# A change to a kernel

A Trainium2 kernel in raw Bass for eight cores. Each change is traced through the code before it is run; then its result is given, and at the end why.

## The inputs

From the reference program:

~~~python
D_MODEL = 2048
BATCH = 1
SEQ = 256
DEPTH = 1
DEC_BATCH = 8
DEC_SEQ = 4
PAST_LEN = 2048
PAGE_SIZE = 128
MIX_WIDTH = D_MODEL
N_HEADS = 8
QK_NOPE = 128
QK_ROPE = 64
QK_HEAD = QK_NOPE + QK_ROPE
V_HEAD = 128
ATTN_WIDTH = N_HEADS * V_HEAD
Q_LORA = 512
KV_LORA = 256
POOL_WIDTH = MIX_WIDTH - ATTN_WIDTH
POOL_WINDOWS = (2, 4, 8, 16)
N_POOL_GROUPS = len(POOL_WINDOWS)
POOL_GROUP = POOL_WIDTH // N_POOL_GROUPS
POOL_HIST = max(POOL_WINDOWS) - 1
IN_WIDTH = Q_LORA + KV_LORA + QK_ROPE + POOL_WIDTH
SPLITS = (Q_LORA, Q_LORA + KV_LORA, Q_LORA + KV_LORA + QK_ROPE)
D_FF = ((8 * D_MODEL + 3 * 256 - 1) // (3 * 256)) * 256
ROPE_THETA = 10000.0
EPS = 1e-6
Q_BLOCK = 128
SCALE = QK_HEAD ** -0.5
kernel_name = "hymba_mla_multiscale_pool_adaln_step"
~~~

The reference program's inputs, by name, type and shape, before any split over the cores:

~~~text
x_prompt: float32 [1, 256, 2048]
x_sample: float32 [8, 4, 2048]
cache_kv_latent: float32 [1, 160, 128, 256]
cache_k_rope: float32 [1, 160, 128, 64]
state_pool: float32 [1, 8, 15, 1024]
page_table: int32 [8, 16]
c_prompt: float32 [1, 2048]
c_sample: float32 [8, 2048]
w_mod: float32 [1, 2048, 12288]
b_mod: float32 [1, 12288]
norm1: float32 [1, 2048]
w_in: float32 [1, 2048, 1856]
q_a_norm: float32 [1, 512]
w_q_b: float32 [1, 512, 1536]
kv_a_norm: float32 [1, 256]
w_kv_b: float32 [1, 256, 2048]
q_norm_nope: float32 [1, 128]
q_norm_rope: float32 [1, 32]
k_norm_nope: float32 [1, 128]
k_norm_rope: float32 [1, 32]
w_pool: float32 [1, 4, 256, 256]
b_pool: float32 [1, 4, 256]
pool_scale: float32 [1, 1024]
w_out: float32 [1, 2048, 2048]
norm2: float32 [1, 2048]
w_gate: float32 [1, 2048, 5632]
w_up: float32 [1, 2048, 5632]
w_down: float32 [1, 5632, 2048]
~~~

## The kernel

This version passes the check below. Parts that the changes do not touch are left out, as marked.

~~~python
from contextlib import ExitStack
import numpy as np
import concourse.bass as bass
from concourse import mybir
P = 128
F32 = mybir.dt.float32
I32 = mybir.dt.int32
ALU = mybir.AluOpType
ACT = mybir.ActivationFunctionType
AX = mybir.AxisListType.X
NCORES = 8
EPS = 1e-6
ROPE_THETA = 10000.0
POOL_WINDOWS = (2, 4, 8, 16)
NEG = -1e30
SLOTS = 9
SLOT = 2048
TABLES = ("bmodT", "vecT", "gqk", "kv_gain", "cosA", "sinA", "mask", "selg", "fold")
HALF_AT = 64
class Chain:
    def __init__(self, eng, sem):
        self.eng, self.sem, self.n = eng, sem, 0
    def link(self, ins):
        ins.then_inc(self.sem, 1)
        self.n += 1
        self.eng.wait_ge(self.sem, self.n)
def hybrid_step(nc, t, o):
    KD, XC = t["xT"].shape[1:]
    D = KD * P
    T = o["y"].shape[0]
    HIST, PW = t["hist"].shape
    NT = HIST - o["hist"].shape[0]
    NO = T - NT
    TE = T + HIST
    S = XC - NT
    KVL = t["wk"].shape[1] * P
    CW = t["cache"].shape[1]
    RP = CW - KVL
    HALF = RP // 2
    NPG = t["pages"].shape[1]
    PAST = NPG * P
    QL = t["w_in"].shape[1] - PW - CW
    KQ, KL, KU = QL // P, KVL // P, PW // P
    H = t["wk"].shape[2] // P
    QKH = 3 * t["w_q_b"].shape[3] // H
    NOPE = QKH - RP
    FF = t["w_down"].shape[0]
    SCALE = float(QKH) ** -0.5
    NG = 6
    KT = S // P
    NKEY = NPG + KT + 1
    R = H * NT
    HG = P // NO
    EG = H // HG
    BLK = 512
    ZKV, ZU = QL, QL + KVL + RP
    FCH = [(c, min(1024, FF - c)) for c in range(0, FF, 1024)]
    assert KD == 16 and T <= HALF_AT and TE <= HALF_AT and KL == 2 and NOPE == P and QL == BLK and PW == 2 * BLK and D == 4 * BLK
    assert KT == 2 and EG == 2 and R == 32 and NPG == 16 and QKH * H == 3 * BLK
    with ExitStack() as ctx:
        sem = lambda name: ctx.enter_context(nc.semaphore(name))
        base = (nc.sbuf_base + 63) // 64 * 64
        top = [base]
        def region(nbytes):
            at = top[0]
            top[0] += (nbytes + 31) // 32 * 32
            assert top[0] <= nc.sbuf_usable_end, (top[0], nc.sbuf_usable_end)
            return at
        def sb(name, shape, dt=F32, at=None):
            n = int(np.prod(shape[1:])) * 4
            return nc.alloc_sbuf_tensor_at(name, shape, dt, offset=region(n) if at is None else at)
        ring = [sb(f"ring{s}", [P, SLOT]) for s in range(SLOTS)]
        RX = region(KD * XC * 4)
        RC = region(NPG * CW * 4)
        xT = sb("xT", [P, KD, XC], at=RX)
        cachetok = sb("cachetok", [P, NPG, CW], at=RC)
        RL = region(KL * PAST * 4)
        latT = sb("latT", [P, KL, PAST], at=RL)
        aT = sb("aT", [P, FF // P, HALF_AT], at=RL)
        krT = sb("krT", [RP, PAST])
        RW = region(KL * H * P * 4)
        wk = sb("wk", [P, KL, H * P], at=RW)
        ext = sb("ext", [P, PW])
        xtok = sb("xtok", [P, 2, BLK])
        RG = region(2 * 2 * XC * 4)
        xsq = [sb(f"xsq{j}", [P, 2, XC], at=RG + 2 * XC * 4 * j) for j in range(2)]
        g1tok = sb("g1tok", [P, 2, BLK], at=RG)
        RM = region(2 * BLK * 4)
        modrow = [sb(f"modrow{s}", [P, BLK], at=RM + BLK * 4 * s) for s in range(2)]
        xacc = sb("xacc", [P, 2, XC], at=RM)
        RQ = region(H * KVL * 4)
        sqk = sb("sqk", [P, H * P], at=RQ)
        wkT = sb("wkT", [P, H, KVL], at=RQ)
        modT = sb("modT", [P, 4, KD, 2])
        bgate = sb("bgate", [4, 2, BLK])
        cT = sb("cT", [P, KD, 2])
        cs = sb("cs", [P, KD, 32])
        ident = sb("ident", [P, P])
        ones = sb("ones", [P, P])
        NVEC = 2 * KD + KQ + 2 * KU
        widths = dict(zip(TABLES, (NG * KD, NVEC, 4, KVL, KT * HALF, KT * HALF, S, 4 * HALF_AT, P)))
        assert sum(widths.values()) == t["tables"].shape[1]
        tables = sb("tables", [P, t["tables"].shape[1]])
        ends = np.cumsum(list(widths.values())).tolist()
        bmodT, vecT, gqk, kvgain, cosA, sinA, mask, selg, fold = (tables[:, e - w:e] for e, w in zip(ends, widths.values()))
        cosA, sinA = (v.rearrange("p (j n) -> p j n", j=KT) for v in (cosA, sinA))
        selg = selg.rearrange("p (j n) -> p j n", j=4)
        norm1T, norm2T = vecT[:, 0:KD], vecT[:, KD:2 * KD]
        qaT = vecT[:, 2 * KD:2 * KD + KQ]
        bpoolT, pscaleT = vecT[:, 2 * KD + KQ:2 * KD + KQ + KU], vecT[:, 2 * KD + KQ + KU:NVEC]
        cosO, sinO = sb("cosO", [T, 1, HALF]), sb("sinO", [T, 1, HALF])
        newmask = sb("newmask", [R, NT])
        cpool = sb("cpool", [TE + HIST, 4, T])
        onehot = sb("onehot", [4, 4, HALF_AT])
        esel = sb("esel", [H, EG, P])
        pages = sb("pages", [P, NPG], I32)
        lane = sb("lane", [P, NPG], I32)
        idx = sb("idx", [P, NPG], I32)
        rx = sb("rx", [P, XC])
        rk = sb("rk", [P, NKEY, H])
        krs = sb("krs", [P, NKEY])
        rkexp = sb("rkexp", [P, NPG, R])
        rkexpN = sb("rkexpN", [NT, R])
        stz = sb("stz", [P, 4])
# ... lines 125 to 140 left out
        PTN = sb("PTN", [NT, R])
# ... lines 142 to 145 left out
        ss1 = sb("ss1", [P, 1])
        rn2 = sb("rn2", [P, 1])
        dn = sb("dn", [P, P])
        qtok = sb("qtok", [T, H, QKH], at=RX)
        sqq = sb("sqq", [T, H * QKH], at=RX + 6144)
        rope_t = [sb(f"rope_t{j}", [P, H, HALF], at=RX + 12288 + 1024 * j) for j in range(4)]
        sS = sb("sS", [R, PAST + NT], at=RX)
        rkBs = sb("rkBs", [P, BLK], at=RX + 8256)
        PTS = sb("PTS", [P, NPG, R], at=RX + 12352)
        dgP = sb("dgP", [P, EG, P], at=RX + 14400)
        junk = sb("junk", [P, 2, BLK], at=RX)
        assert 12288 + 4096 <= KD * XC * 4 and 14400 + EG * P * 4 <= KD * XC * 4
        sP = sb("sP", [P, EG, S], at=RW)
        rkBp = sb("rkBp", [P, EG, S], at=RW + 2048)
        PTP = sb("PTP", [P, KT, EG * P], at=RW + 4096)
        h2T = sb("h2T", [P, KD, HALF_AT], at=RC)
        sg = sb("sg", [P, BLK], at=RC + 4096)
        act_t = [sb(f"act_t{j}", [P, BLK], at=RC + 6144 + 2048 * j) for j in range(2)]
        assert 6144 + 4096 <= NPG * CW * 4
        g2tok = sb("g2tok", [P, 2, BLK], at=RW)
        pair = [ctx.enter_context(nc.psum_tensor(f"pair{i}", [P, 2, BLK], F32)) for i in range(4)]
        B = [pair[i // 2][:, i % 2, :] for i in range(8)]
        slot_full = [sem(f"slot_full{s}") for s in range(SLOTS)]
        page_full = [sem(f"page_full{j}") for j in range(NPG)]
        names = """c_loaded pages_loaded x_loaded ident_loaded wk_loaded small_loaded tile_used idx_ready ones_ready cs_zero st_ready cs_ready x_sq x_added x_turned
            xtok_ready x_ss rx_ms rx_sd x_normed cache_turned cache_T kn_done kn_sq kn_red modrow_ready mod_turned mod_out a1_ready h_dve h_act kv_ready
            z_ss z_ms z_sd cq_ready dq_ready u_ready lat_ready lat_turned latTn_ready krTn_ready rk_ms rk_sd rkexp_ready rkn_ready pool_diff dT_ready
            mixP_ready qc_turned cqT_ready qtok_ready q_roped q_sq q_ms q_sd q_normed q_turned qnT_ready qr_ready wk_turned wkT_ready qabs_done qabs_act
            qabs_dve rkT_turned rkT_ready sn_done s_done rkB_ready s_scaled mS_ready pS_ready dgS_ready pS_turned PTS_ready PTN_ready olS_done olS_ready
            sp_done rkBp_ready mP_ready pP_ready dgP_ready pP_turned PTP_ready olP_done olP_ready mixA_ready x1_ready x1_ss folded n2_ms n2_sd dn_ready
            x1_turned h2_ready silu_ready act_ready act_turned aT_ready y_ready dve_chain act_chain stored stored_h1 caches_stored""".split()
        s = {n: sem(n) for n in names}
        stream, END = [], {}
        def slot_view(n, *dims):
            v = ring[n % SLOTS][:, 0:int(np.prod(dims))]
            if len(dims) == 2:
                v = v.rearrange("p (a b) -> p a b", a=dims[0])
            return v
        def feed(src, *dims, ends=None):
            if len(src.shape) == 3:
                src = src.rearrange("p a b -> p (a b)")
            stream.append((src, dims))
            if ends:
                END[ends] = len(stream)
        rows = lambda w, k, c0, c1: w[k * P:(k + 1) * P, c0:c1]
        w_mod, w_in, w_out, w_down = t["w_mod"], t["w_in"], t["w_out"], t["w_down"]
        MOD_ORDER = (0, 1, 3, 4, 2, 5)
        WOUT_ORDER = [*range(H, KD), *range(H)]
        AT_X = 2
        MODS = (1, 1, 2, 3) + (2, 3) * 5 + (2, 2)
        Z_MODS = 14
        TURN = [next(j + 1 for j in range(NPG) if sum(MODS[:j + 1]) >= KD * (i + 1)) for i in range(2)]
        assert len(MODS) == NPG and TURN[0] > AT_X and TURN[1] < NPG and 3 * KD <= sum(MODS) + Z_MODS < 4 * KD
        GAPS = dict(start=2, pool=2, qc=2, lat=2, kn16=2, kn17=2, kn18=2, wkturn=2, qturn=2, qabs=4, s=4, sp=4, spb=4, pts=4, ptp=3,
# ... lines 200 to 202 left out
        def feed_mods(n):
            for _ in range(n):
                i, k = divmod(mod_at[0], KD)
                g = MOD_ORDER[i]
                feed(w_mod[g, k], D, ends=f"mod{i}" if k == KD - 1 else None)
                mod_at[0] += 1
        def feed_gaps(*names):
            for name in names:
                feed_mods(GAPS[name])
        feed_mods(sum(MODS))
        for k in range(KD):
            feed(rows(w_in, k, 0, w_in.shape[1]), w_in.shape[1], ends="z")
            feed_mods(k < Z_MODS)
        feed_gaps("start", "pool")
        feed(t["w_pool"], 8, PW // 4, ends="pool")
        feed_gaps("qc", "lat")
        for c in range(3):
            feed(t["w_q_b"][c], KQ, BLK, ends=f"q{c}")
        feed_gaps("kn16", "kn17", "kn18", "wkturn", "qturn")
        feed_gaps("qabs", "s", "sp", "spb", "pts", "ptp", "olat")
        feed(t["wv"], KL, H * P, ends="heads")
        feed_gaps("heads")
        for k in WOUT_ORDER:
            feed(rows(w_out, k, 0, D), D, ends="wout")
        for i, (c0, n) in enumerate(FCH):
            kk = SLOT // n
            for q in range(KD // kk):
                for name in ("w_gate", "w_up"):
                    feed(t[name][c0 * KD // SLOT + q], kk, n, ends=f"ff{i}")
        WHOLE, ALL = FF // P - 2, FF // P
        for k in range(WHOLE):
            feed(rows(w_down, k, 0, D), D)
        for a in range(2):
            for k in range(WHOLE, ALL):
                feed(rows(w_down, k, a * D // 2, (a + 1) * D // 2), D // 2, ends=f"down{a}")
        block = ctx.enter_context(nc.Block())
        def bcast(ap, n):
            return ap.unsqueeze(len(ap.shape)).to_broadcast(list(ap.shape) + [n])
        halves = ((0, slice(0, T)), (1, slice(HALF_AT, HALF_AT + T)))
        heads = range(H)
        y = o["y"].rearrange("n (a h c) -> n a h c", a=2, h=2)
        SMALL = dict(tables=tables, bgate=bgate, cosO=cosO, sinO=sinO, newmask=newmask, cpool=cpool, onehot=onehot, esel=esel)
        N_SMALL = len(SMALL) + 1
        @block.sync
        def _(sp):
            sp.dma_start(pages[:, :], t["pages"]).then_inc(s["pages_loaded"], 16)
            sp.dma_start(lane[:, :], t["lane"]).then_inc(s["pages_loaded"], 16)
            for n, (src, dims) in enumerate(stream):
                if n >= SLOTS:
                    sp.wait_ge(s["tile_used"], n - SLOTS + 1)
                sp.dma_start(ring[n % SLOTS][:, 0:int(np.prod(dims))], src).then_inc(slot_full[n % SLOTS], 16)
            for a in range(2):
                sp.wait_ge(s["y_ready"], a + 1)
                sp.dma_start(y[:, a, 0], xtok[0:T, a, :]).then_inc(s["stored"], 16)
            sp.wait_ge(s["stored"], 16 * 2)
            sp.wait_ge(s["stored_h1"], 16 * 2)
            sp.wait_ge(s["caches_stored"], 16 * 6)
        @block.gpsimd
        def _(pool):
            pool.memset(cs[:, :, :], 0.0).then_inc(s["cs_zero"], 1)
            pool.memset(ones[:, :], 1.0).then_inc(s["ones_ready"], 1)
            pool.memset(rk[:, :, :], 1.0)
            pool.memset(krs[:, :], 1.0)
            pool.memset(stz[:, :], 1.0)
            pool.memset(mixT[:, :, :], 0.0).then_inc(s["st_ready"], 1)
            pool.wait_ge(s["idx_ready"], 1)
            for j in range(NPG):
                pool.indirect_dma_start(out=cachetok[:, j, :], out_offset=None, in_=t["cache"],
                                        in_offset=bass.IndirectOffsetOnAxis(ap=idx[:, j:j + 1], axis=0)).then_inc(page_full[j], 16)
            for n, dst in SMALL.items():
                pool.dma_start(dst[tuple(slice(None) for _ in dst.shape)], t[n]).then_inc(s["small_loaded"], 16)
            pool.dma_start(ext[TE:TE + HIST, :], t["hist"]).then_inc(s["small_loaded"], 16)
            pool.dma_start(o["hist"], t["hist"][NT:HIST, :]).then_inc(s["caches_stored"], 16)
            pool.wait_ge(s["u_ready"], 1)
            pool.dma_start(o["u"], ext[0:T, :]).then_inc(s["caches_stored"], 16)
            pool.wait_ge(s["lat_ready"], 1)
            pool.dma_start(o["lat_p"], lattok[0:NO, 0, 0:KVL]).then_inc(s["caches_stored"], 16)
            pool.dma_start(o["kr_p"], lattok[0:NO, 0, KVL:CW]).then_inc(s["caches_stored"], 16)
            pool.dma_start(o["lat_s"], latnew[:, 0:KVL]).then_inc(s["caches_stored"], 16)
            pool.dma_start(o["kr_s"], latnew[:, KVL:CW]).then_inc(s["caches_stored"], 16)
        @block.scalar
        def _(act):
            ch = Chain(act, s["act_chain"])
            act.dma_start(cT[:, :, :], t["cT"]).then_inc(s["c_loaded"], 16)
            act.dma_start(ident[:, :], t["ident"]).then_inc(s["ident_loaded"], 16)
            act.dma_start(wk[:, :, :], t["wk"]).then_inc(s["wk_loaded"], 16)
            for q in range(2):
                act.dma_start(xT[:, q * KD // 2:(q + 1) * KD // 2, :], t["xT"][:, q * KD // 2:(q + 1) * KD // 2, :]).then_inc(s["x_loaded"], 16)
            act.wait_ge(s["c_loaded"], 16)
            act.wait_ge(s["cs_zero"], 1)
            act.activation(cs[:, :, 0:2], cT[:, :, :], ACT.Silu).then_inc(s["cs_ready"], 1)
            def cache_lat(j):
                act.wait_ge(s["cache_turned"], j + 1)
                act.activation(latT[:, :, j * P:(j + 1) * P], B[j % 2][:, 0:KVL].rearrange("p (k n) -> p k n", k=KL), ACT.Copy)
                act.activation(krT[:, j * P:(j + 1) * P], B[j % 2][0:RP, KVL:KVL + P], ACT.Copy).then_inc(s["cache_T"], 1)
            def key_squares(j, n=P):
                act.wait_ge(s["kn_done"], j + 1)
                if j:
                    act.wait_ge(s["kn_red"], j)
                act.activation(sqk[0:n, :].rearrange("p (a n) -> p a n", a=2), pair[1][0:n, :, :], ACT.Square).then_inc(s["kn_sq"], 1)
            def mod_row(i):
                act.wait_ge(s["tile_used"], END[f"mod{i}"])
                if i >= 2:
                    act.wait_ge(s["mod_turned"], i - 1)
                act.activation(modrow[i % 2][:, :], B[6 + i % 2], ACT.Copy).then_inc(s["modrow_ready"], 1)
            cache_lat(0)
            for j in range(NPG):
                if j == AT_X:
                    act.wait_ge(s["x_loaded"], 32)
                    for b in range(KD // 2):
                        if b >= 2:
                            act.wait_ge(s["x_added"], b - 1)
                        act.activation(xsq[b % 2][:, :, :], xT[:, 2 * b:2 * b + 2, :], ACT.Square).then_inc(s["x_sq"], 1)
                    act.wait_ge(s["rx_ms"], 1)
                    act.activation(rx[:, :], rx[:, :], ACT.Sqrt).then_inc(s["rx_sd"], 1)
# ... lines 318 to 331 left out
            act.activation(rk[:, 0:NPG, :], rk[:, 0:NPG, :], ACT.Sqrt).then_inc(s["rk_sd"], 1)
            act.wait_ge(s["tile_used"], END["z"])
            act.wait_ge(s["kn_red"], NPG)
            act.activation(cq[:, :], B[0][0:T, :], ACT.Copy).then_inc(s["cq_ready"], 1)
# ... lines 336 to 351 left out
            for c in range(3):
                act.wait_ge(s["tile_used"], END[f"q{c}"])
                for h, rs in halves:
                    c0 = c * BLK + h * BLK // 2
# ... lines 356 to 366 left out
            def wkT_out(half):
                act.wait_ge(s["wk_turned"], half + 1)
                act.wait_ge(s["kn_red"], NKEY)
                act.activation(wkT[:, 4 * half:4 * half + 4, :].rearrange("p (a h) n -> p a (h n)", a=2), pair[1][:, :, :], ACT.Copy).then_inc(s["wkT_ready"], 1)
# ... lines 371 to 397 left out
            act.activation(olat[:, :, :, NT:T].rearrange("p k h n -> p (k h) n"), B[1].rearrange("p (a n) -> p a n", n=NO), ACT.Copy).then_inc(s["olP_ready"], 1)
            act.wait_ge(s["tile_used"], END["heads"])
            act.activation(mixT[:, 0:H, 0:T], B[0][:, 0:H * T].rearrange("p (h n) -> p h n", h=H), ACT.Copy).then_inc(s["mixA_ready"], 1)
            mod_row(5)
            act.wait_ge(s["x1_ready"], 1)
            act.activation(junk[:, :, :], xtok[:, :, :], ACT.Square, accum_out=ss1[:, 0:1]).then_inc(s["x1_ss"], 1)
            act.wait_ge(s["n2_ms"], 1)
            act.activation(rn2[:, :], rn2[:, :], ACT.Sqrt).then_inc(s["n2_sd"], 1)
            def act_out(c):
                c0, n = FCH[c]
                act.wait_ge(s["act_turned"], c + 1)
                nb = n // 2 // P
                dst = aT[:, c0 // P:(c0 + n) // P, :].rearrange("p (h b) n -> p b h n", h=2)
                act.activation(dst, B[c % 2][:, 0:nb * P].rearrange("p (b h n) -> p b h n", b=nb, h=2), ACT.Copy).then_inc(s["aT_ready"], 1)
            for c, (c0, n) in enumerate(FCH):
                if c:
                    act_out(c - 1)
                    act.wait_ge(s["act_ready"], c)
                act.wait_ge(s["tile_used"], END[f"ff{c}"])
                act.activation(sg[:, 0:n // 2], B[4 + 2 * (c % 2)][:, 0:n // 2], ACT.Silu).then_inc(s["silu_ready"], 1)
            act_out(len(FCH) - 1)
            for a in range(2):
                act.wait_ge(s["y_ready"], a + 1)
                act.dma_start(y[:, a, 1], xtok[HALF_AT:HALF_AT + T, a, :]).then_inc(s["stored_h1"], 16)
        @block.vector
        def _(dve):
            ch = Chain(dve, s["dve_chain"])
            dve.wait_ge(s["pages_loaded"], 32)
            ch.link(dve.tensor_scalar(idx[:, :], pages[:, :], P, None, ALU.mult))
            dve.tensor_tensor(idx[:, :], idx[:, :], lane[:, :], ALU.add).then_inc(s["idx_ready"], 1)
            def key_sums(j, n=P):
                dve.wait_ge(s["kn_sq"], j + 1)
                if j == NPG:
                    dve.wait_ge(s["st_ready"], 1)
                dve.tensor_reduce(rk[0:n, j, :], sqk[0:n, :].rearrange("p (h d) -> p h d", h=H), AX, ALU.add).then_inc(s["kn_red"], 1)
            def mod_out(i):
                dve.wait_ge(s["mod_turned"], i + 1)
                g = MOD_ORDER[i]
                for j in range(4):
                    src = B[5].rearrange("p (b q) -> p b q", b=4)[:, :, 32 * j:32 * j + 2]
                    ins = dve.tensor_tensor(modT[:, i, 4 * j:4 * j + 4, :], src, bcast(bmodT[:, g * KD + 4 * j:g * KD + 4 * j + 4], 2), ALU.add)
                ins.then_inc(s["mod_out"], 1)
            def gate_out(i, dst, a):
                dve.wait_ge(s["mod_turned"], i)
                dve.tensor_copy(dst[:, a, :], B[5]).then_inc(s["mod_out"], 1)
            def modulate_x():
                dve.wait_ge(s["mod_out"], 2)
                dve.scalar_tensor_tensor(out=modT[:, 1, :, :], in0=modT[:, 1, :, :], scalar=1.0, in1=bcast(norm1T, 2),
                                         op0=ALU.add, op1=ALU.mult).then_inc(s["a1_ready"], 1)
                dve.wait_ge(s["a1_ready"], 1)
                dve.wait_ge(s["x_normed"], 1)
                own = lambda i: modT[:, i, :, 1:2].to_broadcast([P, KD, NT])
                ch.link(dve.tensor_tensor(xT[:, :, 0:NT], xT[:, :, 0:NT], own(1), ALU.mult))
                dve.tensor_tensor(xT[:, :, 0:NT], xT[:, :, 0:NT], own(0), ALU.add)
                for k in range(0, KD, 2):
                    ins = dve.tensor_scalar(xT[:, k, NT:XC], xT[:, k, NT:XC], modT[:, 1, k, 0:1], modT[:, 0, k, 0:1], ALU.mult, ALU.add)
                ins.then_inc(s["h_dve"], 1)
            dve.wait_ge(s["st_ready"], 1)
            for j in range(NPG):
                if j == AT_X:
                    dve.wait_ge(s["x_sq"], 1)
                    dve.tensor_copy(xacc[:, :, :], xsq[0][:, :, :]).then_inc(s["x_added"], 1)
                    for b in range(1, KD // 2):
                        dve.wait_ge(s["x_sq"], b + 1)
                        dve.wait_ge(s["x_added"], b)
                        dve.tensor_tensor(xacc[:, :, :], xacc[:, :, :], xsq[b % 2][:, :, :], ALU.add).then_inc(s["x_added"], 1)
                    dve.wait_ge(s["x_ss"], 1)
                    dve.tensor_scalar(rx[:, :], B[7][:, 0:XC], 1.0 / D, EPS, ALU.mult, ALU.add).then_inc(s["rx_ms"], 1)
                    dve.wait_ge(s["x_turned"], 1)
                    dve.tensor_copy(xtok[:, :, :], pair[2][:, :, :]).then_inc(s["xtok_ready"], 1)
                    dve.wait_ge(s["rx_sd"], 1)
# ... lines 469 to 472 left out
                if j == TURN[0]:
                    dve.wait_ge(s["small_loaded"], 16 * N_SMALL)
                    mod_out(0)
                if j == TURN[1]:
                    mod_out(1)
                    modulate_x()
            def key_norms(a, b):
                r = rk[:, a:b, :]
                ch.link(dve.tensor_tensor(r, r, bcast(krs[:, a:b], H), ALU.add))
                dve.tensor_scalar(r, r, 1.0 / QKH, EPS, ALU.mult, ALU.add).then_inc(s["rk_ms"], 1)
# ... lines 483 to 491 left out
            ch.link(dve.scalar_tensor_tensor(out=gqk[:, 0:2], in0=gqk[:, 0:2], scalar=SCALE, in1=gqk[:, 2:4], op0=ALU.mult, op1=ALU.mult))
            dve.wait_ge(s["tile_used"], END["z"])
            for j in range(KT):
                dve.tensor_copy(lattok[:, j, :], B[2 + j][:, 0:CW])
# ... lines 496 to 500 left out
            ch.link(dve.reciprocal(stz[:, :], stz[:, :]))
            dve.tensor_scalar(dq[:, :], ident[0:T, 0:T], stz[0:T, 0:1], None, ALU.mult).then_inc(s["dq_ready"], 1)
            def rope(x, c, sn, out):
                n, a = x.shape[0], x.shape[1]
                x1, x2 = x[:, :, 0:HALF], x[:, :, HALF:RP]
                r = [rope_t[q][0:n, 0:a, :] for q in range(4)]
                for q, (u, v) in enumerate(((x1, c), (x2, sn), (x1, sn), (x2, c))):
                    ins = dve.tensor_tensor(r[q], u, v, ALU.mult)
                ch.link(ins)
                dve.tensor_tensor(out[:, :, 0:HALF], r[0], r[1], ALU.subtract)
                return dve.tensor_tensor(out[:, :, HALF:RP], r[2], r[3], ALU.add)
# ... lines 512 to 519 left out
            dve.tensor_tensor(cqT[:, :, :], B[4][:, 0:KQ * T].rearrange("p (k n) -> p k n", k=KQ), bcast(qaT, T), ALU.mult).then_inc(s["cqT_ready"], 1)
            dve.wait_ge(s["tile_used"], END["pool"])
            mp = mixT[:, H:H + KU, 0:T]
            ch.link(dve.tensor_tensor(mp, B[1][:, 0:KU * T].rearrange("p (m n) -> p m n", m=KU), bcast(bpoolT, T), ALU.add))
# ... lines 524 to 552 left out
            src = B[1][0:RP, 0:H * T].rearrange("p (h n) -> p h n", h=H)
            dve.tensor_scalar(qrS[:, :, :], src[:, :, 0:NT], gqk[0:RP, 1:2], None, ALU.mult)
            dve.tensor_scalar(qrP[:, :, :], src[:, :, NT:T], gqk[0:RP, 1:2], None, ALU.mult).then_inc(s["qr_ready"], 1)
            dve.wait_ge(s["qabs_done"], 1)
            src = B[2][:, 0:H * T].rearrange("p (h n) -> p h n", h=H)
# ... lines 558 to 569 left out
            ch.link(dve.tensor_reduce(mS[:, 0:1], sS[:, :], AX, ALU.max))
            dve.tensor_scalar(mS[:, 0:1], mS[:, 0:1], -1.0, None, ALU.mult).then_inc(s["mS_ready"], 1)
            dve.wait_ge(s["rkBp_ready"], 1)
            fl = lambda x: x[:, :, :].rearrange("p e n -> p (e n)")
            ch.link(dve.tensor_tensor(fl(sP), B[0], fl(rkBp), ALU.mult))
            ch.link(dve.tensor_tensor(sP[:, :, :], sP[:, :, :], mask[:, :].unsqueeze(1).to_broadcast([P, EG, S]), ALU.add))
            ch.link(dve.tensor_reduce(mP[:, :], sP[:, :, :], AX, ALU.max))
            dve.tensor_scalar(mP[:, :], mP[:, :], -1.0, None, ALU.mult).then_inc(s["mP_ready"], 1)
            dve.wait_ge(s["pS_ready"], 1)
            ch.link(dve.reciprocal(dS[:, 0:1], dS[:, 0:1]))
            dve.tensor_scalar(dgS[:, :], ident[0:R, 0:R], dS[:, 0:1], None, ALU.mult).then_inc(s["dgS_ready"], 1)
            dve.wait_ge(s["pP_ready"], 1)
            ch.link(dve.reciprocal(dP[:, :], dP[:, :]))
            for e in range(EG):
                ins = dve.tensor_scalar(dgP[:, e, :], ident[:, :], dP[:, e:e + 1], None, ALU.mult)
            ins.then_inc(s["dgP_ready"], 1)
            dve.wait_ge(s["pS_turned"], 1)
# ... lines 587 to 595 left out
            dve.wait_ge(s["mod_out"], 8)
            dve.wait_ge(s["tile_used"], END["wout"])
            tmp = sqk[:, :].rearrange("p (a n) -> p a n", a=2)
            ch.link(dve.tensor_tensor(tmp, pair[1][:, :, :], g1tok[:, :, :], ALU.mult))
# ... lines 600 to 603 left out
            ch.link(dve.reciprocal(rn2[:, :], rn2[:, :]))
            dve.tensor_scalar(dn[:, :], ident[:, :], rn2[:, 0:1], None, ALU.mult).then_inc(s["dn_ready"], 1)
            for a in range(2):
                dve.wait_ge(s["x1_turned"], a + 1)
# ... lines 608 to 620 left out
            for a in range(2):
                dve.wait_ge(s["tile_used"], END[f"down{a}"])
                ch.link(dve.tensor_tensor(tmp[:, a, :], pair[1][:, a, :], g2tok[:, a, :], ALU.mult))
                dve.tensor_tensor(xtok[:, a, :], xtok[:, a, :], tmp[:, a, :], ALU.add).then_inc(s["y_ready"], 1)
        @block.tensor
        def _(pe):
            tile = [0]
            def take(*dims):
                n = tile[0]
                pe.wait_ge(slot_full[n % SLOTS], 16 * (n // SLOTS + 1))
                assert stream[n][1] == dims, (n, stream[n][1], dims)
                tile[0] += 1
                return slot_view(n, *dims)
            mod = [0]
            def mods_(n):
                for _ in range(n):
                    i, k = divmod(mod[0], KD)
                    w = take(D)
                    if k == 0 and i == 1:
                        pe.wait_ge(s["rx_ms"], 1)
                    if k == 0 and i >= 2:
                        pe.wait_ge(s["modrow_ready"], i - 1)
                    for j in range(4):
                        ins = pe.matmul(B[6 + i % 2][32 * j:32 * j + 32, :], cs[:, k, :], w[:, j * BLK:(j + 1) * BLK],
                                        start=(k == 0), stop=(k == KD - 1), tile_position=(0, 32 * j))
                    ins.then_inc(s["tile_used"], 1)
                    mod[0] += 1
            gap = lambda name: mods_(GAPS[name])
            def mod_turn(i):
                pe.wait_ge(s["modrow_ready"], i + 1)
                if i:
                    pe.wait_ge(s["mod_out"], i)
                else:
                    pe.wait_ge(s["xtok_ready"], 1)
                for b in range(4):
                    ins = pe.transpose(B[5][:, b * P:(b + 1) * P], modrow[i % 2][:, b * P:(b + 1) * P], ident[:, :])
                ins.then_inc(s["mod_turned"], 1)
            def gate_rows(i, n, a):
                pe.wait_ge(s["modrow_ready"], i + 1)
                pe.wait_ge(s["mod_out"], n - 1)
                for h, r in halves:
                    j = 2 * a + h
                    out = B[5][h * HALF_AT:(h + 1) * HALF_AT, :]
                    pe.matmul(out, selg[:, j, :], modrow[i % 2][:, :], start=True, stop=False)
                    ins = pe.matmul(out, onehot[:, j, :], bgate[:, i - 4, :], start=False, stop=True)
                ins.then_inc(s["mod_turned"], 1)
            def cache_turn(j):
                pe.wait_ge(page_full[j], 16)
                if j >= 2:
                    pe.wait_ge(s["cache_T"], j - 1)
                for k in range(KL):
                    pe.transpose(B[j % 2][:, k * P:(k + 1) * P], cachetok[:, j, k * P:(k + 1) * P], ident[:, :])
                pe.transpose(B[j % 2][0:RP, KVL:KVL + P], cachetok[:, j, KVL:CW], ident[:, :]).then_inc(s["cache_turned"], 1)
            def key_heads(j, lat, n=P):
                if j:
                    pe.wait_ge(s["kn_sq"], j)
                for a in range(2):
                    for k in range(KL):
                        ins = pe.matmul(pair[1][0:n, a, :], lat(k), wk[:, k, a * BLK:(a + 1) * BLK], start=(k == 0), stop=(k == KL - 1))
                ins.then_inc(s["kn_done"], 1)
            pe.wait_ge(s["cs_ready"], 1)
            mods_(MODS[0])
            pe.wait_ge(s["ident_loaded"], 16)
            cache_turn(0)
            pe.wait_ge(s["wk_loaded"], 16)
            for j in range(NPG):
                if j:
                    mods_(MODS[j])
                if j == AT_X:
                    pe.wait_ge(s["x_loaded"], 32)
                    for k in range(KD):
                        a, h, b = k // 8, k // 4 % 2, k % 4
                        ins = pe.matmul(pair[2][h * HALF_AT:(h + 1) * HALF_AT, a, b * P:(b + 1) * P], xT[:, k, 0:HALF_AT], ident[:, :], start=True, stop=True)
                    ins.then_inc(s["x_turned"], 1)
                if j == TURN[0]:
                    mod_turn(0)
                if j == TURN[1]:
                    mod_turn(1)
                if j + 1 < NPG:
                    cache_turn(j + 1)
                pe.wait_ge(s["cache_T"], j + 1)
                key_heads(j, lambda k: latT[:, k, j * P:(j + 1) * P])
                if j == AT_X:
                    pe.wait_ge(s["ones_ready"], 1)
                    pe.wait_ge(s["x_added"], KD // 2)
                    for i in range(2):
                        ins = pe.matmul(B[7][:, 0:XC], ones[:, :], xacc[:, i, :], start=(i == 0), stop=(i == 1))
# ... lines 708 to 711 left out
            for k in range(KD):
# ... lines 713 to 716 left out
                for j in range(KT):
                    ins = pe.matmul(B[2 + j][:, 0:CW], xT[:, k, NT + j * P:NT + (j + 1) * P], w[:, ZKV:ZKV + CW], start=(k == 0), stop=(k == KD - 1))
                ins.then_inc(s["tile_used"], 1)
                mods_(k < Z_MODS)
            gap("start")
            pe.wait_ge(s["u_ready"], 1)
            pe.wait_ge(s["small_loaded"], 16 * N_SMALL)
            pe.wait_ge(s["cq_ready"], 1)
            for m in range(KU):
                ins = pe.matmul(B[0][:, m * T:(m + 1) * T], ext[0:TE + HIST, m * P:(m + 1) * P], cpool[:, m // 2, :], start=True, stop=True)
            ins.then_inc(s["pool_diff"], 1)
            gap("pool")
            mod_turn(2)
            pe.wait_ge(s["dq_ready"], 1)
            for k in range(KQ):
                ins = pe.matmul(B[4][:, k * T:(k + 1) * T], cq[:, k * P:(k + 1) * P], dq[:, :], start=True, stop=True)
            ins.then_inc(s["qc_turned"], 1)
            wp = take(8, PW // 4)
            pe.wait_ge(s["dT_ready"], 1)
            pe.wait_ge(s["lat_ready"], 1)
            for m in range(KU):
                g, e = divmod(m, 2)
                for k in range(2):
                    ins = pe.matmul(B[1][:, m * T:(m + 1) * T], wp[:, 2 * g + k, e * P:(e + 1) * P], dT[:, 2 * g + k, :], start=(k == 0), stop=(k == 1))
            ins.then_inc(s["tile_used"], 1)
            gap("qc")
            for k in range(KL):
                for j in range(KT):
                    pe.transpose(B[2][:, k * S + j * P:k * S + (j + 1) * P], lattok[:, j, k * P:(k + 1) * P], ident[:, :])
            for j in range(KT):
                pe.transpose(B[3][0:RP, j * P:(j + 1) * P], lattok[:, j, KVL:CW], ident[:, :])
            for k in range(KL):
                pe.transpose(B[3][:, S + k * NT:S + (k + 1) * NT], latnew[:, k * P:(k + 1) * P], ident[0:NT, 0:NT])
            pe.transpose(B[3][0:RP, S + KL * NT:S + (KL + 1) * NT], latnew[:, KVL:CW], ident[0:NT, 0:NT]).then_inc(s["lat_turned"], 1)
            gap("lat")
            pe.wait_ge(s["cqT_ready"], 1)
            pe.wait_ge(s["mixP_ready"], 1)
            for c in range(3):
                w = take(KQ, BLK)
                for k in range(KQ):
                    for h in range(2):
                        ins = pe.matmul(B[(0, 1, 4)[c]][h * HALF_AT:h * HALF_AT + T, 0:BLK // 2], cqT[:, k, :], w[:, k, h * BLK // 2:(h + 1) * BLK // 2],
                                        start=(k == 0), stop=(k == KQ - 1))
                ins.then_inc(s["tile_used"], 1)
            pe.wait_ge(s["latTn_ready"], 1)
            pe.wait_ge(s["krTn_ready"], 1)
# ... lines 763 to 766 left out
            def wk_turn(half):
                for h in range(4):
                    for k in range(KL):
                        c0 = (4 * half + h) * P
                        ins = pe.transpose(pair[1][:, h // 2, (2 * (h % 2) + k) * P:(2 * (h % 2) + k + 1) * P], wk[:, k, c0:c0 + P], ident[:, :])
                ins.then_inc(s["wk_turned"], 1)
            pe.wait_ge(s["kn_sq"], NKEY)
# ... lines 774 to 776 left out
            for h in heads:
                pe.transpose(B[0][:, h * T:(h + 1) * T], qtok[:, h, 0:NOPE], ident[0:T, 0:T])
            for h in heads:
                ins = pe.transpose(B[1][0:RP, h * T:(h + 1) * T], qtok[:, h, NOPE:QKH], ident[0:T, 0:T])
            ins.then_inc(s["q_turned"], 1)
            pe.wait_ge(s["wkT_ready"], 1)
# ... lines 783 to 786 left out
            for k in range(KL):
                for h in heads:
                    ins = pe.matmul(B[(4, 2)[k]][:, h * T:(h + 1) * T], wkT[:, h, k * P:(k + 1) * P], qnT[:, h * T:(h + 1) * T], start=True, stop=True)
            ins.then_inc(s["qabs_done"], 1)
            pe.wait_ge(s["rkn_ready"], 1)
            for j in range(KT):
                ins = pe.matmul(B[3][0:H, j * P:(j + 1) * P], rk[:, NPG + j, :], ident[:, :], start=True, stop=True)
            ins.then_inc(s["rkT_turned"], 1)
            gap("qabs")
# ... lines 796 to 799 left out
            def scores(out, q, qr_, lat, kr):
                for k in range(KL):
                    pe.matmul(out, q(k), lat(k), start=(k == 0), stop=False)
                return pe.matmul(out, qr_, kr, start=False, stop=True)
            qS = lambda k: flat(qabsS[:, k, :, :])
            scores(B[4][0:R, 0:NT], qS, flat(qrS[:, :, :]), lambda k: latTn[:, k, S:S + NT], krTn[:, S:S + NT])
            pe.matmul(B[4][0:R, 8:8 + NT], rkexpN[:, :], ident[0:NT, 0:NT], start=True, stop=True).then_inc(s["sn_done"], 1)
            pe.wait_ge(s["rkexp_ready"], 1)
            pe.wait_ge(s["rkT_ready"], 1)
# ... lines 809 to 813 left out
            for j in [b * 4 + i for i in range(4) for b in range(4)]:
                b = j // 4
                ins = pe.matmul(B[2][block_of(b)[0], (j % 4) * P:(j % 4 + 1) * P], rkexp[:, j, :], ident[:, :], start=True, stop=True, tile_position=(0, b * R))
            ins.then_inc(s["s_done"], 1)
            mod_turn(3)
            gap("s")
            for e in range(EG):
                pe.wait_ge(s["s_scaled"], 4)
                hs = slice(e * HG, (e + 1) * HG)
                scores(B[0][:, e * S:(e + 1) * S], lambda k: flat(qabsP[:, k, hs, :]), flat(qrP[:, hs, :]), lambda k: latTn[:, k, 0:S], krTn[:, 0:S])
            gap("sp")
            for e in range(EG):
                ins = pe.matmul(B[1][:, e * S:(e + 1) * S], esel[:, e, :], rkT[:, :], start=True, stop=True)
            ins.then_inc(s["sp_done"], 1)
            gap("spb")
            pe.wait_ge(s["dgS_ready"], 1)
            pe.wait_ge(s["rkB_ready"], 1)
            for j in range(NPG):
                pe.matmul(B[2][:, j * R:(j + 1) * R], sS[:, j * P:(j + 1) * P], dgS[:, :], start=True, stop=True)
            pe.matmul(B[3][0:NT, 0:R], sS[:, PAST:PAST + NT], dgS[:, :], start=True, stop=True).then_inc(s["pS_turned"], 1)
            gate_rows(4, 5, 0)
            gap("pts")
            pe.wait_ge(s["dgP_ready"], 1)
            for j in range(KT):
                for e in range(EG):
                    ins = pe.matmul(B[0][:, (j * EG + e) * P:(j * EG + e + 1) * P], sP[:, e, j * P:(j + 1) * P], dgP[:, e, :], start=True, stop=True)
            ins.then_inc(s["pP_turned"], 1)
            gate_rows(4, 6, 1)
# ... lines 842 to 859 left out
            for h in heads:
                for k in range(KL):
                    ins = pe.matmul(B[0][:, h * T:(h + 1) * T], wv[:, k, h * P:(h + 1) * P], olat[:, k, h, :], start=(k == 0), stop=(k == KL - 1))
            ins.then_inc(s["tile_used"], 1)
            gap("heads")
            def rows_of(x, first):
                return x if first else x[:, 0:T]
            def blocks(x, w, first, last):
                lhsT, M = rows_of(x, first), HALF_AT if first else T
                for j in range(4):
                    a, h = divmod(j, 2)
                    ins = pe.matmul(pair[1][h * HALF_AT:h * HALF_AT + M, a, :], lhsT, w[:, j * BLK:(j + 1) * BLK], start=first, stop=last)
                return ins
            for n, k in enumerate(WOUT_ORDER):
# ... lines 874 to 876 left out
                ins = blocks(mixT[:, k, :], w, n == 0, n == KD - 1)
                ins.then_inc(s["tile_used"], 1)
                if n in (3, 6):
                    gate_rows(5, 7 + (n == 6), int(n == 6))
            pe.wait_ge(s["x1_ss"], 1)
            pe.matmul(B[4][:, 0:1], fold[:, :], ss1[:, 0:1], start=True, stop=True).then_inc(s["folded"], 1)
            pe.wait_ge(s["dn_ready"], 1)
            for a in range(2):
# ... lines 885 to 887 left out
            def act_turn(c):
                c0, n = FCH[c]
                pe.wait_ge(s["act_ready"], c + 1)
                if c >= 2:
                    pe.wait_ge(s["aT_ready"], c - 1)
                for b in range(n // 2 // P):
                    ins = pe.transpose(B[c % 2][:, b * P:(b + 1) * P], act_t[c % 2][:, b * P:(b + 1) * P], ident[:, :])
                ins.then_inc(s["act_turned"], 1)
            for c, (c0, n) in enumerate(FCH):
# ... lines 897 to 901 left out
                for q in range(KD // kk):
                    for bank in (4, 5):
# ... lines 904 to 906 left out
                        for i in range(kk):
                            k = q * kk + i
                            for h in range(2):
                                out = B[bank + 2 * (c % 2)][h * HALF_AT:h * HALF_AT + (T if k else HALF_AT), 0:w_]
                                ins = pe.matmul(out, rows_of(h2T[:, k, :], k == 0), w[:, i, h * w_:(h + 1) * w_], start=(k == 0), stop=(k == KD - 1))
                        ins.then_inc(s["tile_used"], 1)
                    if c and q == 1:
                        act_turn(c - 1)
            for k in range(WHOLE):
# ... lines 916 to 918 left out
                pe.wait_ge(s["aT_ready"], next(i + 1 for i, (c0, n) in enumerate(FCH) if k * P < c0 + n))
                blocks(aT[:, k, :], w, k == 0, False).then_inc(s["tile_used"], 1)
            for a in range(2):
                for k in range(WHOLE, ALL):
                    w = take(D // 2)
                    for h in range(2):
                        ins = pe.matmul(pair[1][h * HALF_AT:h * HALF_AT + T, a, :], aT[:, k, 0:T], w[:, h * BLK:(h + 1) * BLK], start=False, stop=(k == ALL - 1))
                    ins.then_inc(s["tile_used"], 1)
            assert tile[0] == len(stream)
def _order(core, S, NO, HIST):
    p0 = core * NO
    near = [*range(p0, p0 + NO), *((p0 - HIST + i) % S for i in range(HIST))]
    return near + [i for i in range(S) if i not in set(near)]
def _tables(core, S, NO, NT, HIST, past, RP, H, NPG):
    T, TE = NO + NT, NO + NT + HIST
    inv = np.float32(1.0) / (ROPE_THETA ** (np.arange(0, RP, 2) / RP)).astype(np.float32)
    def angles(pos):
        return (np.asarray(pos, np.float32)[:, None] * inv).astype(np.float32).astype(np.float64)
# ... lines 937 to 973 left out
def kernel(**inputs):
# ... lines 975 to 978 left out
    _, S, D = a["x_prompt"].shape
    NB, NT = a["x_sample"].shape[:2]
    NO = S // NCORES
    _, NPHYS, PAGE, KVL = a["cache_kv_latent"].shape
    RP = a["cache_k_rope"].shape[3]
    HIST, PW = a["state_pool"].shape[2:]
    NPG = a["page_table"].shape[1]
    NOPE = a["q_norm_nope"].shape[1]
    H = a["w_q_b"].shape[2] // (NOPE + RP)
    KD, KL = D // P, KVL // P
# ... lines 989 to 1009 left out
    for core in range(NCORES):
# ... lines 1011 to 1019 left out
    T = NO + NT
    outs = {"y": (T, D), "lat_p": (NO, KVL), "kr_p": (NO, RP), "lat_s": (NT, KVL), "kr_s": (NT, RP), "u": (T, PW), "hist": (HIST - NT, PW)}
    nc = _bacc.Bacc("TRN2", target_bir_lowering=False, num_devices=NCORES)
    t = {n[3:]: nc.dram_tensor(n, v.shape, mybir.dt.from_np(v.dtype), kind="ExternalInput").ap() for n, v in in_maps[0].items()}
    o = {n: nc.dram_tensor(f"out_{n}", sh, F32, kind="ExternalOutput").ap() for n, sh in outs.items()}
# ... lines 1025 to 1033 left out
~~~

## The check

Each version is built for the chip and then run in the instruction-level simulator with its race detector on. The run must end, and the outputs must be finite and agree with the reference within bounds. A version can fail by a data race, a semaphore race, a deadlock, NaN or inf, wrong values, a read of memory that it has not written, or a refusal by the build. The simulator fills memory that was never written with NaN and refuses most reads of bytes that still belong to an earlier tile. The race detector takes semaphore waits and drains, with what follows from them, as order. Queue order serves between TensorE's matmuls and transposes, except in the row-tile case below; on another engine it does not order a compute instruction's write after an earlier compute instruction's read, whatever the distance. It also counts as data races, when nothing orders them, two engines on one PSUM bank and 32-partition quadrant, reads included; two matmuls from different row tiles of one tiling mode into one bank and quadrant; and two Pool instructions in which different Q7 cores both read or both write the same 16 partitions, the cores being counted from each operand's start partition. A wait on an engine's compute instruction covers its earlier compute instructions. Most reads of SBUF or PSUM bytes last written under another tensor's name are refused, padding included.

## Change 1, to the kernel above

~~~diff
--- before.py
+++ after.py
@@ -97,6 +97,8 @@
         cs = sb("cs", [P, KD, 32])
         ident = sb("ident", [P, P])
         ones = sb("ones", [P, P])
+        colno = sb("colno", [P, P], at=RW)
+        rowno = sb("rowno", [P, 1], at=RW + P * 4)
         NVEC = 2 * KD + KQ + 2 * KU
         widths = dict(zip(TABLES, (NG * KD, NVEC, 4, KVL, KT * HALF, KT * HALF, S, 4 * HALF_AT, P)))
         assert sum(widths.values()) == t["tables"].shape[1]
@@ -167,7 +169,7 @@
         B = [pair[i // 2][:, i % 2, :] for i in range(8)]
         slot_full = [sem(f"slot_full{s}") for s in range(SLOTS)]
         page_full = [sem(f"page_full{j}") for j in range(NPG)]
-        names = """c_loaded pages_loaded x_loaded ident_loaded wk_loaded small_loaded tile_used idx_ready ones_ready cs_zero st_ready cs_ready x_sq x_added x_turned
+        names = """c_loaded pages_loaded x_loaded numbered ident_ready wk_loaded small_loaded tile_used idx_ready ones_ready cs_zero st_ready cs_ready x_sq x_added x_turned
             xtok_ready x_ss rx_ms rx_sd x_normed cache_turned cache_T kn_done kn_sq kn_red modrow_ready mod_turned mod_out a1_ready h_dve h_act kv_ready
             z_ss z_ms z_sd cq_ready dq_ready u_ready lat_ready lat_turned latTn_ready krTn_ready rk_ms rk_sd rkexp_ready rkn_ready pool_diff dT_ready
             mixP_ready qc_turned cqT_ready qtok_ready q_roped q_sq q_ms q_sd q_normed q_turned qnT_ready qr_ready wk_turned wkT_ready qabs_done qabs_act
@@ -245,9 +247,9 @@
         N_SMALL = len(SMALL) + 1
         @block.sync
         def _(sp):
-            sp.dma_start(pages[:, :], t["pages"]).then_inc(s["pages_loaded"], 16)
-            sp.dma_start(lane[:, :], t["lane"]).then_inc(s["pages_loaded"], 16)
             for n, (src, dims) in enumerate(stream):
+                if n == 1:
+                    sp.dma_start(pages[:, :], t["pages"]).then_inc(s["pages_loaded"], 16)
                 if n >= SLOTS:
                     sp.wait_ge(s["tile_used"], n - SLOTS + 1)
                 sp.dma_start(ring[n % SLOTS][:, 0:int(np.prod(dims))], src).then_inc(slot_full[n % SLOTS], 16)
@@ -259,6 +261,9 @@
             sp.wait_ge(s["caches_stored"], 16 * 6)
         @block.gpsimd
         def _(pool):
+            pool.iota(lane[:, :], pattern=[[0, NPG]], base=0, channel_multiplier=1)
+            pool.iota(colno[:, :], pattern=[[1, P]], base=0, channel_multiplier=0, allow_small_or_imprecise_dtypes=True)
+            pool.iota(rowno[:, :], pattern=[[0, 1]], base=0, channel_multiplier=1, allow_small_or_imprecise_dtypes=True).then_inc(s["numbered"], 1)
             pool.memset(cs[:, :, :], 0.0).then_inc(s["cs_zero"], 1)
             pool.memset(ones[:, :], 1.0).then_inc(s["ones_ready"], 1)
             pool.memset(rk[:, :, :], 1.0)
@@ -284,7 +289,6 @@
         def _(act):
             ch = Chain(act, s["act_chain"])
             act.dma_start(cT[:, :, :], t["cT"]).then_inc(s["c_loaded"], 16)
-            act.dma_start(ident[:, :], t["ident"]).then_inc(s["ident_loaded"], 16)
             act.dma_start(wk[:, :, :], t["wk"]).then_inc(s["wk_loaded"], 16)
             for q in range(2):
                 act.dma_start(xT[:, q * KD // 2:(q + 1) * KD // 2, :], t["xT"][:, q * KD // 2:(q + 1) * KD // 2, :]).then_inc(s["x_loaded"], 16)
@@ -422,7 +426,9 @@
         @block.vector
         def _(dve):
             ch = Chain(dve, s["dve_chain"])
-            dve.wait_ge(s["pages_loaded"], 32)
+            dve.wait_ge(s["numbered"], 1)
+            dve.tensor_scalar(ident[:, :], colno[:, :], rowno[:, 0:1], None, ALU.is_equal).then_inc(s["ident_ready"], 1)
+            dve.wait_ge(s["pages_loaded"], 16)
             ch.link(dve.tensor_scalar(idx[:, :], pages[:, :], P, None, ALU.mult))
             dve.tensor_tensor(idx[:, :], idx[:, :], lane[:, :], ALU.add).then_inc(s["idx_ready"], 1)
             def key_sums(j, n=P):
@@ -680,7 +686,7 @@
                 ins.then_inc(s["kn_done"], 1)
             pe.wait_ge(s["cs_ready"], 1)
             mods_(MODS[0])
-            pe.wait_ge(s["ident_loaded"], 16)
+            pe.wait_ge(s["ident_ready"], 1)
             cache_turn(0)
             pe.wait_ge(s["wk_loaded"], 16)
             for j in range(NPG):
~~~

### Trace

1. The diff, hunk by hunk.
 - Allocation: `colno` [128,128] fp32 is placed `at=RW`, and `rowno` [128,1] is placed at `RW + P * 4`. Neither takes new space.
 - Names: `ident_loaded` goes, and `numbered` and `ident_ready` come.
 - Sync queue: the `lane` DMA is removed. The `pages` DMA moves to just before stream tile 1.
 - Pool queue: three `iota` instructions go to the head, writing `lane`, `colno` and `rowno`. The last one increments `numbered`.
 - Scalar queue: the `ident` DMA is removed.
 - Vector queue: wait `numbered` ≥ 1, compute `ident` with `is_equal`, increment `ident_ready`, then wait `pages_loaded` ≥ 16 where it was 32.
 - Tensor queue: the wait on `ident_loaded` ≥ 16 becomes `ident_ready` ≥ 1.

2. Byte ranges at `RW`.
 - The line is `RW = region(KL * H * P * 4)`. KL = 2, H = 8 and P = 128, so the region holds 2 × 8 × 128 × 4 = 8192 bytes per partition.
 - `colno` takes bytes 0 to 511 and `rowno` takes 512 to 515, so the two do not overlap each other and both fit.
 - `wk` is `sb("wk", [P, KL, H * P], at=RW)` and takes bytes 0 to 8191, that is, both scratch tensors entirely.
 - The other tenants (`sP` at +0, `rkBp` at +2048, `PTP` at +4096, `g2tok` at +0) belong to later phases. The live neighbour at the start is `wk`.

3. Semaphore counts.
 - `pages_loaded` now receives one DMA of 16 and is waited at 16.
 - `numbered` receives 1 from the last iota and is waited at 1.
 - `ident_ready` receives 1 and is waited at 1 by PE.
 - Each has a single producer event, so no wait can be met by a different increment. No printed line still names `ident_loaded`.

4. Can the moved `pages` load starve anything?
 - On the sync queue tile 0 is issued at n = 0. At n = 1 the `pages` DMA goes out, then tile 1.
 - `if n >= SLOTS` first waits at n = 9, which is after `pages`. The vector wait therefore depends on nothing that PE must do first.
 - The new chain is pool iota → vector `ident` → PE transpose, and pool's first three instructions wait on nothing. No cycle arises.
 - Pool's later `idx_ready` wait needs vector, which needs `numbered` (already given) and `pages`. That closes too.

5. `lane`: are its bytes written before `idx` reads them?
 - The first iota writes int32 `lane[:, :]` with pattern step 0 over 16 entries and `channel_multiplier=1`. Every entry is the partition number.
 - Vector reads it in `dve.tensor_tensor(idx..., lane..., ALU.add)`, after waiting on `numbered`. That increment sits on a later Pool instruction, and the check lets such a wait cover the earlier ones.
 - The DMA contents of `lane` are built on left-out lines, but page × 128 plus lane number is consistent with `PAGE_SIZE = 128`.

6. `ident` values and operands.
 - `colno[p, n] = n` and `rowno[p] = p`, both fp32 and small enough to be exact. The equality gives 1.0 on the diagonal and 0.0 elsewhere.
 - `rowno[:, 0:1]` is a [P,1] pointer scalar in SBUF starting at partition 0, as `colno` does. The Trainium skill's VectorE page allows a [P,1] operand read per partition.
 - Every operand is 4-byte aligned in a 32-byte-aligned region. GpSimd touches no PSUM here.

7. Readers of `ident`.
 - PE's first use is `cache_turn(0)`, behind `pe.wait_ge(s["ident_ready"], 1)`. Later PE uses follow in the same queue.
 - Vector's first printed use is `dq`, `tensor_scalar(dq[:, :], ident[0:T, 0:T], ...)`. Before it vector waits on `tile_used` at `END["z"]`, which PE reaches only after passing `ident_ready`. The write is therefore ordered before that read.

8. Pool neighbours.
 - The iotas write three disjoint tensors, and the following memsets write `cs`, `ones`, `rk`, `krs`, `stz` and `mixT`. None reads what an iota wrote, and each starts at partition 0.
 - No two Pool instructions share bytes across different Q7 cores.

9. Question: what orders the `wk` DMA against the scratch tensors at `RW`?
 - The scalar queue now begins:
 `act.dma_start(cT[:, :, :], t["cT"])`
 `act.dma_start(wk[:, :, :], t["wk"]).then_inc(s["wk_loaded"], 16)`
 - The first scalar waits, `act.wait_ge(s["c_loaded"], 16)` and `act.wait_ge(s["cs_zero"], 1)`, come after the `wk` and `xT` DMAs have been issued. No wait stands before the `wk` DMA.
 - That DMA writes bytes `RW` to `RW + 8191` on all 128 partitions.
 - On Pool, `pool.iota(colno[:, :], ...)` writes `RW` to `RW + 511` and `pool.iota(rowno[:, :], ...)` writes `RW + 512` to `RW + 515`, also with no wait before them.
 - Two writers of one range, a DMA and Pool, thus run with nothing between them.

10. Could an indirect order exist?
 - `wk_loaded` is waited only by PE, at `pe.wait_ge(s["wk_loaded"], 16)`, after `cache_turn(0)`. That orders PE's readers of `wk` after the DMA and says nothing about the iotas.
 - `numbered` is waited only by vector, and `ident_ready` only by PE. Neither reaches the scalar queue ahead of the DMA.
 - `cs_zero` follows the iotas on Pool and is waited by scalar, but only after the DMA was issued, so it comes too late.
 - The Trainium skill's architecture overview says that the engines run in parallel and synchronise only through semaphores. No order follows.

11. The vector read has the same hole.
 - `dve.tensor_scalar(ident[:, :], colno[:, :], rowno[:, 0:1], None, ALU.is_equal)` reads bytes `RW` to `RW + 515` after `numbered`, with no order against the `wk` write.
 - If the DMA landed between iota and compare, weights would be compared instead of numbers. If it landed before the iotas, column numbers would remain in `wk`.
 - By likely timing the iotas and the compare finish first. The `wk` load is 1 MiB, and the Trainium skill's DMA page puts about 2 µs of fixed cost on each transfer. The values could then come out right, and the read need not meet bytes written under the name `wk`. The accesses remain unordered whichever lands first.

12. Weighing. The semaphore counts, the identity's values, the `lane` numbers and the moved `pages` load all hold. The overlay on `wk` does not: the `wk` DMA is unordered against two Pool writes and one vector read of the same bytes. That race exists on every schedule. A refused read of another tensor's bytes, or wrong values, would need the DMA to land early and ranks below it. The forecast is a data race in SBUF over the region at `RW`.

Verdict before the run: it fails with a data race (chance of passing: 3 in 100).

### Result

The version failed with a data race.

~~~text
RaceCondition: Single-core race (core 0)
WRITE(wk_63) without proper synchronization with prior op READ(colno_80) which is DVE instruction #1, but this WRITE is only synchronized with DVE instructions through #0. The current op is SDMA packets on HWDGE queue of Activation (qActDynamicHW) engines 0,1,2,3,4,5,6,7,8,9,10,11,12,13,14,15 (#1 on engine 0).
Prior Instruction I-1020 : DVE TensorScalarPtr wait:S[numbered]>=1 out=[dt.float32@ident_78_set:[[128, 128], [1, 128]]] in=[dt.float32@colno_80_set:[[128, 128], [1, 128]], dt.float32@rowno_81_set:[[1, 128], [1, 1]]] op0=AluOpType.is_equal reverse0=False op1=AluOpType.bypass reverse1=False apply_transpose=False is_tensor_scalar_addr=False is_scalar_tensor_tensor=False is_tensor_tensor_scan=False negate_second_output=False  update:S[ident_ready]++1
Current Instruction I-761 : ACT DMACopy out=[dt.float32@wk_63_set:[[2048, 128], [1, 2048]]] in=[dt.float32@in_wk_set:[[2048, 128], [1, 2048]]] queue=qActDynamicHW mode=Copy oob_is_err=True cce_op=AluOpType.bypass single_packet=False ant_dge_precooked=True  update:S[wk_loaded]+=16
~~~

## Trying a fix

Step 11 found the reported pair (steps 9 and 10 give the missing order): WRITE(wk_63) is I-761 on the Activation queue, READ(colno_80) is I-1020, DVE #1. The write must wait for `ident_ready`, whose compare already follows both iotas through `numbered`.

~~~diff
--- before.py
+++ after.py
@@ -290,4 +290,5 @@
             ch = Chain(act, s["act_chain"])
             act.dma_start(cT[:, :, :], t["cT"]).then_inc(s["c_loaded"], 16)
+            act.wait_ge(s["ident_ready"], 1)
             act.dma_start(wk[:, :, :], t["wk"]).then_inc(s["wk_loaded"], 16)
             for q in range(2):
~~~

The wait puts the `wk` DMA after the compare, and through `numbered` after the iotas. `ident_ready` rises to 1 without anything from the scalar queue, so no cycle forms, and a second waiter changes no count. No bytes are added. The DMA then rewrites the whole region before PE reads `wk`. The remaining risk is a second fault that the first one hid, such as an early use of `ident` on left-out lines; a pass is likely. Chance of passing: 93 in 100.

The patched version passed the check.

The pass confirms that the wait closes the race, with no second fault behind it in this check; the patched version was not run on a chip. The patch cures the fault and keeps the whole change. It gives up the `wk` load's overlap with the iotas and the compare, and holds the `xT` loads too. "The write must wait for `ident_ready`" is too strong: scratch on bytes free at start-up, likely those at `RQ`, would also do.

## Why change 1 failed

The deciding rule is the one that step 10 takes from the Trainium skill's architecture overview: engines synchronise only through semaphores. The same page calls unsynchronised access to the same memory a real hazard. Before the change `ident` came by its own DMA into its own bytes, and at start-up `wk` had the region at `RW` to itself, so its load needed no wait. The change put `colno` and `rowno` on those bytes and left the load without a wait, so a chip could compare weights or keep column numbers in `wk`. Which order occurs there was not run.

The trace in hindsight. The forecast was right. Step 9 decided it by finding no wait before the `wk` DMA, and step 11 held for the vector read. Step 11's "By likely timing the iotas and the compare finish first" was a guess; the report lists the read as the prior op, but settles no chip timing. Step 5's `lane` contents rested on left-out lines. The patched version keeps the iotas, `lane` and the moved `pages` load, so those doubts close for the check. The iota writes against `wk`, found in step 9 but not reported, are ordered there too, because the compare waits on `numbered`.

To carry over. When a change overlays start-up scratch on an existing region, list every tenant of that region, including one loaded by a DMA issued before any wait, and look for a semaphore that holds that DMA until the scratch's last reader is done.
